# A change to a kernel

A Trainium2 kernel in Tile. Each change is traced through the code before it is run; then its result is given, and at the end why.

## The inputs

From the reference program:

~~~python
D_MODEL = 1024
BATCH = 1
SEQ = 512
DEPTH = 1
DEC_BATCH = 8
DEC_SEQ = 4
PAST_LEN = 4096
PAGE_SIZE = 128
H_A = 4
DK = 256
DV = 512
RET_CHUNK = 128
ROPE_BASE = 10000.0
GM_WIDTH = 1024
GM_GROUPS = 8
GM_GC = GM_WIDTH // GM_GROUPS
GM_CHUNK = 128
D_FF = 4 * D_MODEL
PLE_DIM = 256
EPS = 1e-6
Q_W = H_A * DK
V_W = H_A * DV
IN_SPLITS = (Q_W, Q_W, V_W, V_W, GM_WIDTH, GM_WIDTH, D_MODEL, D_MODEL)
IN_W = sum(IN_SPLITS)
kernel_name = "retnet_gmlp_gated_hybrid_step"
_drawn_inputs = setup_inputs
def setup_inputs(seed: int = 0) -> dict:
    key = jax.random.key(seed)
    ks = jax.random.split(key, 24)
    f = jnp.float32
    def nrm(k, shape, scale):
        return jax.random.normal(k, shape, f) * scale
    def gain(k, shape):
        return 1.0 + 0.05 * jax.random.normal(k, shape, f)
    return {
        "x_prompt": nrm(ks[0], (BATCH, SEQ, D_MODEL), 1.0),
        "x_sample": nrm(ks[1], (DEC_BATCH, DEC_SEQ, D_MODEL), 1.0),
        "p_prompt": nrm(ks[2], (DEPTH, BATCH, SEQ, PLE_DIM), 1.0),
        "p_sample": nrm(ks[3], (DEPTH, DEC_BATCH, DEC_SEQ, PLE_DIM), 1.0),
        "state_ret": nrm(ks[4], (DEPTH, DEC_BATCH, H_A, DK, DV), 0.1),
        "g_mix": gain(ks[5], (DEPTH, D_MODEL)),
        "w_in": nrm(ks[6], (DEPTH, D_MODEL, IN_W), D_MODEL ** -0.5),
        "g_ret": gain(ks[7], (DEPTH, V_W)),
        "w_s": nrm(ks[8], (DEPTH, GM_GROUPS, GM_CHUNK, GM_CHUNK), 0.5 * GM_CHUNK ** -0.5),
        "b_s": 1.0 + 0.01 * jax.random.normal(ks[9], (DEPTH, GM_GROUPS, GM_CHUNK), f),
        "g_gm": gain(ks[10], (DEPTH, GM_WIDTH)),
        "w_br_a": nrm(ks[11], (DEPTH, V_W, D_MODEL), V_W ** -0.5),
        "w_br_b": nrm(ks[12], (DEPTH, GM_WIDTH, D_MODEL), GM_WIDTH ** -0.5),
        "w_o": nrm(ks[13], (DEPTH, D_MODEL, D_MODEL), D_MODEL ** -0.5),
        "g_mlp": gain(ks[14], (DEPTH, D_MODEL)),
        "w_up": nrm(ks[15], (DEPTH, D_MODEL, D_FF), D_MODEL ** -0.5),
        "w_down": nrm(ks[16], (DEPTH, D_FF, D_MODEL), D_FF ** -0.5),
        "g_ple": gain(ks[17], (DEPTH, D_MODEL)),
        "w_pg": nrm(ks[18], (DEPTH, D_MODEL, D_MODEL), D_MODEL ** -0.5),
        "w_pp": nrm(ks[19], (DEPTH, PLE_DIM, D_MODEL), PLE_DIM ** -0.5),
        "g_final": gain(ks[20], (D_MODEL,)),
    }
def setup_inputs(seed=0):
    import zlib
    import numpy as np
    out = dict(_drawn_inputs(seed))
    spreads = {}
    factors = {}
    for name, (base, spread) in spreads.items():
        noise = np.random.default_rng([zlib.crc32(name.encode()), seed]).standard_normal(out[name].shape)
        drawn = base * np.exp(spread * noise) if base else spread * noise
        out[name] = __import__('jax').numpy.asarray(drawn.astype(out[name].dtype))
    for name, factor in factors.items():
        out[name] = (out[name] * factor).astype(out[name].dtype)
    return out
~~~

## The kernel

This version passes the check below. Parts that the changes do not touch are left out, as marked.

~~~python
from collections import deque
from contextlib import ExitStack
import concourse.bass as bass
import concourse.tile as tile
from concourse import mybir
from concourse.masks import make_identity
F32 = mybir.dt.float32
F32R = mybir.dt.float32r
AF = mybir.ActivationFunctionType
ALU = mybir.AluOpType
PSUM = bass.MemoryType.PSUM
P = 128
D = 1024
KD = D // P
LP = 512
NB = 8
LS = 4
NS = NB * LS
T = LP + NS
TH = T // 2
H = 4
DK = 256
DV = 512
PAST = 4096
EPS = 1e-6
GROUPS = 8
SLAB = 1024
N_SLOTS = 62
MORE = (7, 5)
ROOM1 = (4, 3, 0, 3)
ROOM2 = (1, 1, 1, 6)
# ... lines 32 to 38 stand in the diff
VALUES = (1, 2)
AHEAD = (2, 3, 4, 6, 8, 10, 11, 12)
STATE = (4, 5, 6, 8, 10, 12, 13, 14)
PROMPT_STATE = (2, 4)
PROMPT_OUTPUT = (9, 11, 16, 17)
END = (18, 19, 20, 22)
LAST = KD - 4
CHUNKS = ((0, 1), (1, 2), (3, 2), (5, 2), (7, 1))
G_MIX, G_MLP, G_PLE, G_FINAL, G_RET, G_GM = 0, 8, 16, 24, 32, 48
N_G = 56
class Slots:
# ... lines 50 to 52 left out
    def grow(self, pool, n):
        for _ in range(n):
            self.free.append(len(self.pools))
            self.pools.append(pool)
    def get(self, dtype=F32):
        i = self.free.popleft()
        self.count += 1
        t = self.pools[i].tile([P, T], dtype, tag=f"s{i}", name=f"s{i}_{self.count}")
        self.where[id(t)] = (i, t)
        return t
    def put(self, *tiles):
        for t in tiles:
            i, _ = self.where.pop(id(t))
            self.free.append(i)
def halves(ap):
    return ap.rearrange("p (a b) -> p a b", a=2)
def layer(tc, a, o):
    nc = tc.nc
    act, dve, pool, pe = nc.scalar, nc.vector, nc.gpsimd, nc.tensor
    with ExitStack() as ctx:
        enter = ctx.enter_context
        cp = enter(tc.tile_pool(name="const", bufs=1))
        wp = enter(tc.tile_pool(name="weights", bufs=4))
        sp = enter(tc.tile_pool(name="slots", bufs=1))
        head_pools = ExitStack()
        hp = head_pools.enter_context(tc.tile_pool(name="heads", bufs=1))
        psd = [head_pools.enter_context(tc.tile_pool(name="psd", bufs=2, space=PSUM))]
        psm = [head_pools.enter_context(tc.tile_pool(name="psm", bufs=4, space=PSUM))]
        slots = Slots(sp, N_SLOTS)
        get, put = slots.get, slots.put
        pending = []
        def later(n, fn):
            pending.append([n, fn])
        def chores(plan):
            for n, fn, *args in sorted(plan, key=lambda p: p[0]):
                later(n, lambda fn=fn, args=args: fn(*args))
        def tick():
# ... lines 90 to 93 left out
            for _, fn in due:
                fn()
        def split(hi, lo, src):
            act.copy(hi, src)
            dve.tensor_tensor(out=lo, in0=src, in1=hi.bitcast(F32), op=ALU.subtract)
        class Feed:
            def __init__(self):
                self.jobs, self.loaded, self.parts, self.steps = deque(), deque(), deque(), deque()
                self.raws, self.hls, self.busy, self.sums = [], [], 0, None
                self.limit = {"wide": 0, "small": 0, "slots": 2}
            def room(self, pool_, raws, hls, smalls, ahead):
                self.raws = [(pool_, raws)] * raws + self.raws
                self.hls = [(pool_, hls)] * hls + self.hls
                self.limit["wide"] += hls
                self.limit["small"] += smalls
                self.ahead, self.small_pool = ahead, pool_
                self.raw_turn, self.hl_turn = deque(self.raws), deque(self.hls)
            def plan(self, kind, *srcs):
                self.jobs.append((kind, srcs))
            def raw(self):
                pool_, n = self.raw_turn[0]
# ... lines 115 to 121 stand in the diff
                    if self.busy >= len(self.raws) or (fast and not self.limit["small"]):
                        return
                    if fast and self.sums is None:
                        self.sums = self.load_sums(*srcs)
                        continue
                    self.jobs.popleft()
                    if fast:
# ... lines 129 to 140 stand in the diff
                nc.sync.dma_start(t[:, 512:], s1[:, :512])
                pool.dma_start(t, s1, accum_op=ALU.add)
                return t
            def load_pair(self, s0, s1):
                v, t = self.raw(), self.sums
                self.sums = None
                w = self.small_pool.tile([P, 512], F32, tag="raw2", name="raw2", bufs=2)
# ... lines 148 to 160 stand in the diff
                split(t[:, :512], t[:, 512:], src)
                return [(t[:, :512], t[:, 512:])]
            def stay(self, src):
                part = []
                for i in range(2):
                    hi, lo = get(F32R), get(F32R)
                    split(hi[:, :512], lo[:, :512], src[:, i * 512 : (i + 1) * 512])
                    part.append((hi, lo))
                return part
            def expand(self, kind, tiles):
                def done(part, n):
                    self.busy -= n
                    return part
                if kind == "fast":
                    v, t, w = tiles
                    def sums():
                        part = self.wide(t)
                        dve.tensor_tensor(out=t[:, 512:], in0=t[:, 512:], in1=v[:, :512], op=ALU.add)
                        dve.tensor_tensor(out=t[:, :512], in0=t[:, 512:], in1=v[:, 512:], op=ALU.add)
                        return part
                    return [
                        ("wide", lambda: self.wide(v)),
                        ("wide", sums),
                        ("small", lambda: self.small(w)),
                        ("wide", lambda: done(self.wide(t), 2)),
# ... lines 186 to 192 stand in the diff
                        if not self.loaded:
                            self.load()
                        if not self.loaded:
                            return
                        self.steps.extend(self.expand(*self.loaded.popleft()))
                    what, fn = self.steps[0]
                    if sum(p[0] == what for p in self.parts) + held.get(what, 0) >= self.limit[what]:
                        return
                    self.steps.popleft()
                    self.parts.append((what, fn()))
            def take(self, **held):
                self.fill(self.ahead, **held)
                self.load()
                return self.parts.popleft()[1]
        feed = Feed()
        feed.room(wp, *ROOM1)
        def at(w, e):
            n = SLAB // len(w)
# ... lines 211 to 220 left out
        def dense(ps, parts, some=(0, 1), first=True, last=True):
            n = len(parts)
            for i, (wh, wl, xh, xl) in enumerate(parts):
                if i % 2 == 0:
                    tick()
                for j, (w, x) in enumerate(((wh, xh), (wh, xl), (wl, xh))):
                    for s in some:
                        pe.matmul(
# ... lines 229 to 231 left out
                            start=first and i == 0 and j == 0,
# ... lines 233 to 235 left out
        def tile_of(xs):
            w = feed.take()
            ps = Product()
            dense(ps, [(*at(w, k * P), *xs[k]) for k in range(KD)])
            return ps
        lo_half, hi_half = slice(0, TH), slice(TH, T)
        def operand_steps(x0, x1, plain=None):
            res, held, temps = {}, [], []
            def sums():
# ... lines 245 to 247 left out
                dve.scalar_tensor_tensor(
                    out=ta[:, hi_half], in0=ta[:, lo_half], scalar=-1.0, in1=x1[:, hi_half],
                    op0=ALU.mult, op1=ALU.subtract,
                )
            def more_sums():
                ta, tb = temps
                dve.tensor_tensor(out=tb[:, lo_half], in0=x1[:, hi_half], in1=x0[:, hi_half], op=ALU.subtract)
                dve.scalar_tensor_tensor(
                    out=tb[:, hi_half], in0=ta[:, hi_half], scalar=-1.0, in1=x1[:, lo_half],
                    op0=ALU.mult, op1=ALU.subtract,
                )
            def blocks():
                if plain is None:
                    b0, h1, l1 = get(F32R), get(F32R), get(F32R)
                    split(b0[:, lo_half], b0[:, hi_half], x0[:, lo_half])
                    split(h1, l1, x1)
                    held.extend((b0, h1, l1))
                    res["B00"] = b0[:, lo_half], b0[:, hi_half]
                else:
                    (h0, l0), (h1, l1) = plain
# ... lines 268 to 287 left out
        def fast_run(pairs):
            def go(ps, w, c, ops, name, first=False):
                tick()
                for k in range(4):
                    (wh, wl), (xh, xl) = at(w, c * 512 + k * P), ops[k][0][name]
                    for j, (a_, b_) in enumerate(((wh, xh), (wh, xl), (wl, xh))):
                        pe.matmul(ps, a_, b_, start=first and k == j == 0, stop=k == 3 and j == 2,
                                  skip_group_check=True)
            def begin(ops, **held):
                pa, w0 = bank("fa")[:, :TH], feed.take(**held)
                go(pa, w0, 0, ops, "B00", True)
                return pa, w0
            now = begin(pairs[0][0])
            for i, (ops, to) in enumerate(pairs):
                add = isinstance(to, tuple)
                pa, w0 = now
                t0, t1, out = get(), get(), Product()
                pb, pc = out.p
                act.copy(t0[:, lo_half], pa)
                w1 = feed.take(wide=1)
                go(pc, w1, 1, ops, "T1", True)
                if add:
                    x0, x1 = to
                    dve.tensor_tensor(out=x1[:, hi_half], in0=x1[:, hi_half], in1=pc, op=ALU.subtract)
                w3, w2 = feed.take(wide=2), feed.take(wide=2, small=1)
                go(pa, w2, 1, ops, "T2")
                act.copy(t0[:, hi_half], pa)
                if add:
                    dve.tensor_tensor(out=x0, in0=x0, in1=t0, op=ALU.add)
                go(pb, w0, 1, ops, "B10", True)
                go(pa, w1, 0, ops, "T3")
                act.activation(t1[:, hi_half], pa, AF.Copy, scale=-1.0)
                if not add:
                    dve.tensor_tensor(out=t1[:, hi_half], in0=t1[:, hi_half], in1=pc, op=ALU.subtract)
                    act.activation(t1[:, hi_half], t1[:, hi_half], to)
                if i + 1 < len(pairs):
                    now = begin(pairs[i + 1][0], wide=1, small=1)
                go(pa, [w3[0], w3[0]], 0, ops, "T4")
                if add:
                    act.activation(t1[:, lo_half], pa, AF.Copy, scale=-1.0)
                    dve.tensor_tensor(out=x1, in0=x1, in1=t1, op=ALU.add)
                else:
                    act.activation(t1[:, lo_half], pa, to, scale=-1.0)
                go(pc, w2, 0, ops, "B11")
                if add:
                    dve.tensor_tensor(out=halves(x0), in0=halves(x0), in1=out.all, op=ALU.add)
                    put(t0, t1)
                    yield to
                else:
                    dve.tensor_tensor(out=halves(t0), in0=halves(t0), in1=out.all, op=ALU.add)
                    act.activation(t0, t0, to)
                    yield t0, t1
        def first_two(xs, turns):
            w, ps = [feed.take(), feed.take(wide=1)], [Product(), Product()]
            for ks in turns:
                for i in range(2):
                    dense(ps[i], [(*at(w[i], k * P), *xs[k]) for k in ks], first=ks[0] == 0, last=ks[-1] == KD - 1)
            return ps
        def tiles_from(xs):
            yield from first_two(xs, (range(KD - 2), range(KD - 2, KD)))
            for _ in range(2, KD):
                yield tile_of(xs)
        def operand(t):
            hi, lo = get(F32R), get(F32R)
            split(hi, lo, t)
            put(t)
            return hi, lo
        def bank3(ps, pairs, rows=P):
            n = len(pairs)
# ... lines 357 to 369 stand in the diff
            both = two_banks("norm") if len(psd) > 1 and not single else None
            for j, (c0, c1) in enumerate(cols):
                ps = (both[:, j] if both is not None else bank("norm"))[:, : c1 - c0]
                for i, t in enumerate(totals):
                    pe.matmul(ps, ones, t[:, c0 - at0 : c1 - at0], start=i == 0, stop=i == len(totals) - 1)
                mean.append(ps)
            for (c0, c1), ps in zip(cols, mean):
                act.activation(r[:, c0:c1], ps, AF.Sqrt, bias=eps, scale=1.0 / n)
            c = slice(cols[0][0], cols[-1][1])
            dve.reciprocal(r[:, c], r[:, c])
            return r
        def scaled_split(src, g):
            hi, lo = get(F32R), get(F32R)
            act.activation(hi, src, AF.Copy, scale=g)
            dve.scalar_tensor_tensor(
                out=lo, in0=src, scalar=g, in1=hi.bitcast(F32), op0=ALU.mult, op1=ALU.subtract
            )
            return hi, lo
        def plan_branch_a(h):
            for m2 in range(4):
# ... lines 390 to 402 stand in the diff
            for k in range(8):
                feed.plan("plain", a[n][k])
        for n in ("w_up", "w_down"):
            for k in range(8):
                feed.plan("plain", a[n][k])
        def plan_up(f, ks):
            for k in ks:
                feed.plan("fast", a["w_up"][8 * f + k], a["w_up"][8 * f + k + 4])
        def plan_down(f):
            for k in range(0, 8, 2):
                feed.plan("fast", a["w_down"][8 * f + k], a["w_down"][8 * f + k + 1])
# ... lines 414 to 418 left out
        feed.plan("plain", a["w_pp"][0])
        plan_down(3)
        feed.plan("plain", a["w_pp"][1])
        for i in range(KD):
            feed.plan("stay" if i <= LAST else "plain", a["w_pg"][i])
        eps = cp.tile([P, 1], F32, tag="eps", name="eps")
        dve.memset(eps, EPS)
        gcols = cp.tile([P, N_G], F32, tag="gcols", name="gcols")
        nc.sync.dma_start(gcols, a["gcols"])
        ones = cp.tile([P, P], F32, tag="ones", name="ones")
        dve.memset(ones, 1.0)
        ps = bank("warm")
        for _ in range(WARM):
            pe.matmul(ps[:, :P], ones, ones, start=True, stop=True)
        warm = cp.tile([P, 1], F32, tag="warm", name="warm")
# ... lines 434 to 451 stand in the diff
        st_dec = cp.tile([P, H, 4], F32, tag="st_dec", name="st_dec")
        sts = cp.tile([96, H], F32, tag="sts", name="sts")
        maskb = cp.tile([96, NB], F32, tag="maskb", name="maskb")
        dsam = cp.tile([96, H, NS], F32, tag="dsam", name="dsam")
        fold = cp.tile([64, NS], F32, tag="fold", name="fold")
        for t, n in ((st_dec, "st_dec"), (sts, "sts"), (maskb, "maskb"), (dsam, "dsam"), (fold, "fold")):
            nc.sync.dma_start(t, a[n])
        ident = cp.tile([P, P], F32, tag="ident", name="ident")
# ... lines 460 to 468 stand in the diff
            return tile_of(xs)
        def times_r1(ps):
            t = get()
            dve.tensor_tensor(out=halves(t), in0=ps.all, in1=halves(r1s["r"]), op=ALU.mult)
            return t
        def copied(ps):
            t = get()
            act.copy(halves(t), ps.all)
            return t
        def halved(t):
            hi, lo = get(F32R), get(F32R)
            split(hi, lo, t)
            return t, hi, lo
        def pair():
            return [copied(next_in()) for _ in range(2)]
        new_xs = []
        def normalise(k):
            t = xs_raw[k]
            dve.scalar_tensor_tensor(out=t, in0=t, scalar=g(G_MIX, k), in1=r1s["r"], op0=ALU.mult, op1=ALU.mult)
            new_xs.append(operand(t))
# ... lines 489 to 492 left out
        def rotary(o1, o2, r=None):
            if r is not None:
                for t in (o1, o2):
                    dve.tensor_tensor(out=t, in0=t, in1=r, op=ALU.mult)
            b, d = get(), get()
            dve.tensor_tensor(out=d, in0=o1, in1=sin, op=ALU.mult)
            dve.tensor_tensor(out=o1, in0=o1, in1=cos, op=ALU.mult)
            dve.tensor_tensor(out=b, in0=o2, in1=sin, op=ALU.mult)
            dve.tensor_tensor(out=o2, in0=o2, in1=cos, op=ALU.mult)
            dve.tensor_tensor(out=o1, in0=o1, in1=b, op=ALU.subtract)
            dve.tensor_tensor(out=o2, in0=o2, in1=d, op=ALU.add)
            put(b, d)
        acc_a = [None] * KD
        def branch_a(h, ya):
            for m2 in range(4):
                w = feed.take()
                for i in range(2):
                    m = 2 * m2 + i
                    ps = Product()
                    dense(ps, [(*at(w, k * 256 + i * P), *ya[k]) for k in range(4)])
                    if h == 0:
                        acc_a[m] = get()
                    if h == 0:
                        act.copy(halves(acc_a[m]), ps.all)
                    else:
                        dve.tensor_tensor(out=halves(acc_a[m]), in0=halves(acc_a[m]), in1=ps.all, op=ALU.add)
            for y in ya:
                put(*y)
        class Head:
            pass
        def head_tables(c):
# ... lines 524 to 526 left out
            c.qmask = hp.tile([P, NB * NS], F32, tag="qmask", name="qmask")
            q.dma_start(c.qmask, a["qmask"][c.h])
        def queries(c, o1, o2):
            c.qs = hp.tile([P, 2, NS], F32, tag="qs", name="qs")
            c.q, c.qhl = [], []
            for i, t in enumerate((o1, o2)):
                pool.tensor_copy(c.qs[:, i], t[:, LP:])
                hi, lo = get(F32R), get(F32R)
                split(hi, lo, t)
                put(t)
                c.q.append((hi, lo))
            for i in range(2):
                f, hl = get(), get(F32R)
                f3 = f[:, :256].rearrange("p (b s) -> p b s", b=NB)
                hl3 = hl[:, :512].rearrange("p (b s) -> p b s", b=NB)
                dve.tensor_tensor(
                    out=f3,
                    in0=c.qs[:, i, None, :].to_broadcast([P, NB, NS]),
# ... lines 545 to 649 left out
        def state_ahead(c, b):
            km = hp.tile([96, DK], F32R, tag="km", name="km", bufs=2)
            act.activation(km, c.k3.bitcast(F32), AF.Copy, scale=maskb[:, b : b + 1])
            raw = hp.tile([P, 2, DV], F32, tag="state", name="state", bufs=STATES)
            nc.sync.dma_start(raw, a["state"][b, c.h].rearrange("(i p) v -> p i v", i=2))
            parts = []
# ... lines 656 to 660 left out
        def sample_state(c, b):
# ... lines 662 to 665 left out
            km, raw, parts = c.states.pop(b)
# ... lines 667 to 742 left out
        def gates(c):
            c.gate = []
            for m2 in range(2):
                for i in range(2):
                    ps, t = next_in(), get()
                    act.activation(halves(t), ps.all, AF.Sigmoid)
                    dve.scalar_tensor_tensor(
                        out=halves(t), in0=ps.all, scalar=g(G_RET, 4 * c.h + 2 * m2 + i), in1=halves(t),
                        op0=ALU.mult, op1=ALU.mult,
                    )
                    c.gate.append(t)
        before = None
        for h in range(H):
# ... lines 756 to 759 left out
            if h == 0:
                q = [copied(ps) for ps in first_two(xs, [(k,) for k in range(KD)])]
                start_norm()
                r = r1s["r"]
                chores([(2 * j, normalise, j) for j in range(KD)])
                k = [times_r1(next_in()) for _ in range(2)]
# ... lines 766 to 769 left out
            plan = [(n[0], rotary, *k), (n[1], keys, c, *k), (n[2], rotary, *q, r), (n[3], queries, c, *q)]
            n = KEYS[h > 0]
            plan += [(n[0], sample_keys, c), (n[1], keys_by_token, c, 0), (n[2], keys_by_token, c, 1)]
            plan += [(SCORES[h > 0] + j, scores, c, j) for j in range(4)]
            chores(plan)
            if before is not None:
                branch_a(before.h, before.ya)
            if h == H - 1:
# ... lines 778 to 780 left out
            plan = [(n, fn, c, *args) for n, fn, *args in (
# ... lines 782 to 785 left out
            for b in range(NB):
                plan += [(AHEAD[b], state_ahead, c, b), (STATE[b], sample_state, c, b)]
            chores(plan + [(END[3] + m, group_normed, c, m) for m in range(4)])
            gates(c)
            before = c
        gvt = [[None, None] for _ in range(5)]
        def gated_by_token(m, t):
            if m % 4 == 0:
                for x in gvt:
# ... lines 795 to 802 left out
            pe.transpose(pg2[:NS, :P], t[:, LP:], ident)
            put(t)
            cols = slice((m % 4) * P, (m % 4 + 1) * P)
            for j in range(4):
                act.copy(gvt[j][m // 4][:, cols], ps[:, j * P : (j + 1) * P])
            act.copy(gvt[4][m // 4][:NS, cols], pg2[:NS, :P])
        def tiles_in(fn):
            t2 = []
            for _ in range(2):
                ps, t = next_in(), get()
                act.activation(halves(t), ps.all, fn)
                t2.append(t)
            return t2
        x_ops = []
        def x_operands(k):
            x2 = get(), get()
            for i in range(2):
                m = k + 4 * i
                nc.sync.dma_start(x2[i], a["xT"][m * P : (m + 1) * P, :])
                dve.scalar_tensor_tensor(
                    out=x2[i], in0=x2[i], scalar=g(G_MIX, m), in1=r1s["r"], op0=ALU.mult, op1=ALU.mult
                )
            x_ops.append(operands(*x2, (xs[k], xs[k + 4])))
# ... lines 826 to 845 stand in the diff
            )
            pool.affine_select(
# ... lines 848 to 862 stand in the diff
                head_pools.close()
                psd.append(enter(tc.tile_pool(name="psd2", bufs=3, space=PSUM)))
                psm.append(enter(tc.tile_pool(name="psm2", bufs=2, space=PSUM)))
                wp2 = enter(tc.tile_pool(name="weights2", bufs=1))
                feed.room(wp2, *ROOM2)
                slots.grow(enter(tc.tile_pool(name="slots2", bufs=1)), MORE[0])
                gp = ExitStack()
                gm = gp.enter_context(tc.tile_pool(name="gmlp", bufs=1, side="right"))
                wst = gm.tile([P, GROUPS, P], F32, tag="wst", name="wst")
                wss = gm.tile([NS, GROUPS, NB, LS], F32, tag="wss", name="wss")
                bs = gm.tile([P, GROUPS, P], F32, tag="bs", name="bs")
# ... lines 874 to 892 stand in the diff
                c = slice(i * 512, (i + 1) * 512)
                pool.dma_start(ggm[i][:NS, :512], a["ggm"][:, c])
                dve.tensor_tensor(
                    out=ggm[i][:NS, :512], in0=ggm[i][:NS, :512], in1=gvt[4][i][:NS, :512], op=ALU.mult
# ... lines 897 to 911 stand in the diff
            both = two_banks("sp")
            ps, pg2 = both[:, 0], both[:, 1]
            for j in range(4):
                pe.matmul(ps[:, j * P : (j + 1) * P], gvt[j][m // 4][:, cols], wst[:, m], start=True, stop=True)
            pe.matmul(
                pg2[:, :NS], gvt[4][m // 4][:NS, cols], wss[:, m].rearrange("p b t -> p (b t)"), start=True, stop=True
            )
            t = get()
            dve.scalar_tensor_tensor(
# ... lines 921 to 923 left out
                in1=bs[:, m, None, :].to_broadcast([P, 4, P]),
                op0=ALU.mult,
                op1=ALU.add,
            )
            dve.scalar_tensor_tensor(
                out=t[:, LP:].rearrange("p (b n) -> p b n", b=NB),
                in0=pg2[:, :NS].rearrange("p (b n) -> p b n", b=NB),
                scalar=g(G_GM, m),
                in1=bs[:, m, None, :LS].to_broadcast([P, NB, LS]),
                op0=ALU.mult,
                op1=ALU.add,
# ... lines 935 to 942 stand in the diff
            put(*t2)
        for x in gvt:
            put(*x)
        gp.close()
        slots.grow(enter(tc.tile_pool(name="slots3", bufs=1, side="right")), MORE[1])
        def gated(m):
            yb[m] = operand(us[m])
        chores([(1 + 3 * m, gated, m) for m in range(KD)])
        for t2 in fast_run([(x_ops, AF.Sigmoid)] * 4):
# ... lines 952 to 954 left out
        for _, held in x_ops:
            put(*held)
        merged = []
        for m in range(KD):
            ps, t = tile_of(yb), get()
            dve.tensor_tensor(out=halves(t), in0=ps.all, in1=halves(sig_b[m]), op=ALU.mult)
            dve.tensor_tensor(out=t, in0=t, in1=acc_a[m], op=ALU.add)
            put(sig_b[m], acc_a[m])
            merged.append(operand(t))
        for x in yb:
            put(*x)
        hs, hg = [None] * KD, [None] * KD
        total = get()
        for m, ps in enumerate(tiles_from(merged)):
            x = hs[m] = get()
            nc.sync.dma_start(x, a["xT"][m * P : (m + 1) * P, :])
            dve.tensor_tensor(out=halves(x), in0=halves(x), in1=ps.all, op=ALU.add)
            hg[m] = scaled_split(x, g(G_MLP, m))
            add_square(total, x, m == 0)
# ... lines 974 to 976 left out
        def norm2():
            r2s["r"] = inverse_rms([total], D)
            put(total)
        def up(ps, k):
            t = get()
            if k < 2:
                act.activation(halves(t), ps.all, AF.Relu)
                if k == 0:
                    norm2()
                dve.tensor_tensor(out=t, in0=t, in1=r2s["r"], op=ALU.mult)
            else:
                dve.scalar_tensor_tensor(
                    out=halves(t), in0=ps.all, scalar=0.0, in1=halves(r2s["r"]), op0=ALU.max, op1=ALU.mult
                )
            act.activation(t, t, AF.Square)
            return operand(t)
        normed = []
        def normed_operands(k):
            x2 = get(), get()
            for i in range(2):
                m = k + 4 * i
                dve.scalar_tensor_tensor(
                    out=x2[i], in0=hs[m], scalar=g(G_MLP, m), in1=r2s["r"], op0=ALU.mult, op1=ALU.mult
                )
            normed.append(operands(*x2))
# ... lines 1002 to 1005 left out
        for k, ps in enumerate(tiles_from(hg)):
            mid.append(up(ps, k))
# ... lines 1008 to 1011 left out
        for m, ps in enumerate(tiles_from(mid)):
            if m < 2:
                normed_operands(m + 2)
            dve.tensor_tensor(out=halves(hs[m]), in0=halves(hs[m]), in1=ps.all, op=ALU.add)
# ... lines 1016 to 1019 left out
        def make_mid(f, k, t2):
# ... lines 1021 to 1024 left out
            for n, fn in enumerate(steps):
                later(n, fn)
                if n == 2:
                    later(n, lambda: put(*t2))
        def free(ops):
            for _, held in ops:
                put(*held)
        pes = []
        def embedded(i):
# ... lines 1034 to 1036 left out
            later(6, lambda: (split(hi, lo, t), put(t)))
            pes.append((hi, lo))
        ups = {f: [(normed, AF.Relu)] * 4 for f in mids}
        downs = {f: [(mids[f], (hs[2 * i], hs[2 * i + 1])) for i in range(4)] for f in mids}
        order = [("up", 1, k) for k in range(4)]
        for f in (1, 2):
            order += [("up", f + 1, 0)] + [("down", f, k) for k in range(4)] + [("up", f + 1, k) for k in range(1, 4)]
        run = fast_run([{"up": ups, "down": downs}[n][f][k] for n, f, k in order])
        for (n, f, k), t2 in zip(order, run):
            if n == "up":
# ... lines 1047 to 1050 left out
                if f == 3 and k == 1:
                    chores([(2, embedded, 0), (5, embedded, 1)])
            elif k == 3:
                free(mids[f])
                make_mid(f + 1, 0, spare.pop(f + 1))
        for _ in range(8):
# ... lines 1057 to 1059 left out
        def embeds():
            w = feed.take()
            for m in range(4):
                t, ps = get(), Product()
                dense(ps, [(*at(w, k * 512 + m * P), *pes[k]) for k in range(2)])
                act.copy(halves(t), ps.all)
                pps.append(t)
        embeds()
        hg = [None] * KD
        total = get()
        for i, t2 in enumerate(fast_run(downs[3])):
            for m in (2 * i, 2 * i + 1):
                hg[m] = scaled_split(hs[m], g(G_PLE, m))
                add_square(total, hs[m], m == 0)
# ... lines 1074 to 1077 left out
        wgs, r3, finish = [], None, None
        class Half:
            def __init__(self, area, i, s):
                self.p = {s: area[:, i, :TH]}
        def gate_tiles(s, ms, turns=(range(KD),)):
            areas = [two_banks("pg") for _ in range(0, len(ms), 2)]
            ws = []
            for m in ms:
                if s == 0:
                    wgs.append(feed.take(wide=max(0, m - LAST - 1)))
                ws.append(wgs[m])
            for ks in turns:
                for i, w in enumerate(ws):
                    dense(
                        Half(areas[i // 2], i % 2, s), [(*at(w, k * P), *hg[k]) for k in ks], (s,),
                        first=ks[0] == 0, last=ks[-1] == KD - 1,
                    )
            return areas
        quarters = [(i * TH // 2, (i + 1) * TH // 2) for i in range(4)]
        for s in range(2):
            half = slice(s * TH, (s + 1) * TH)
            order = [*range(KD)] if s == 0 else [*range(LAST + 1, KD), *range(LAST + 1)]
            todo, squares = [], None
            for i in range(0, KD, 2):
# ... lines 1102 to 1107 stand in the diff
                if r3 is None:
                    r3 = inverse_rms([total], D, single=True)
                    put(total)
                if finish:
                    finish()
                    finish = None
                end = s == 1 and i == KD - 2
                t, sq = get(), get()
                x2 = [(t[:, j * TH : (j + 1) * TH], sq[:, j * TH : (j + 1) * TH], m) for j, m in enumerate(ms)]
                if not end:
                    both = r3[:, None, half].to_broadcast([P, 2, TH])
                    dve.tensor_tensor(out=halves(t), in0=area, in1=both, op=ALU.mult)
                    act.activation(t, t, AF.Sigmoid)
                for j, (t1, sq1, m) in enumerate(x2):
# ... lines 1122 to 1128 stand in the diff
                        dve.tensor_tensor(out=t1[:, p], in0=t1[:, p], in1=pps[m][:, c], op=ALU.mult)
                        dve.tensor_tensor(out=hs[m][:, c], in0=hs[m][:, c], in1=t1[:, p], op=ALU.add)
                        if m == order[-1]:
                            dve.tensor_tensor(out=sq1[:, p], in0=hs[m][:, c], in1=hs[m][:, c], op=ALU.mult)
                        else:
                            act.activation(sq1[:, p], hs[m][:, c], AF.Square)
                put(t)
                if i == 0:
                    squares = sq
                elif i < KD - 2:
                    dve.tensor_tensor(out=squares, in0=squares, in1=sq, op=ALU.add)
                    put(sq)
                else:
                    dve.tensor_tensor(
                        out=squares[:, :TH], in0=squares[:, :TH], in1=squares[:, TH:], op=ALU.add
                    )
                    dve.tensor_tensor(out=squares[:, :TH], in0=squares[:, :TH], in1=sq[:, :TH], op=ALU.add)
                if s:
                    for m in ms:
# ... lines 1148 to 1151 left out
            def finish(s=s, half=half, squares=squares, sq=sq):
                scaled = {}
                for m in (2, 5):
                    scaled[m] = get()
                    act.activation(scaled[m][:, half], hs[m][:, half], AF.Copy, scale=g(G_FINAL, m))
# ... lines 1157 to 1161 left out
                for m0, n in CHUNKS:
                    yt = get()
                    y = yt[:, : n * TH].rearrange("p (m t) -> p m t", m=n)
                    for i in range(n):
                        m = m0 + i
                        if m in scaled:
                            dve.tensor_tensor(out=y[:, i], in0=scaled[m][:, half], in1=r4[:, half], op=ALU.mult)
                            put(scaled[m])
                        else:
                            dve.scalar_tensor_tensor(
                                out=y[:, i], in0=hs[m][:, half], scalar=g(G_FINAL, m), in1=r4[:, half],
                                op0=ALU.mult, op1=ALU.mult,
# ... lines 1174 to 1179 left out
def _tables(np):
# ... lines 1181 to 1185 left out
    gam = 1.0 - 2.0 ** (-5.0 - np.arange(H))
    p = np.arange(P)
    scale = DK**-0.5
    c = np.arange(LP)
    diff = c[None, :] - p[:, None]
    dtab = np.zeros((H, P, 640))
    dtab[:, :, P:] = np.where(diff >= 0, gam[:, None, None] ** np.maximum(diff, 0), 0.0) * scale
    st = gam[None, :, None] ** (LP - 1 - P * np.arange(4)[None, None, :] - p[:, None, None]) * scale
    s = np.arange(NS)
    r = np.arange(96) % NS
    sts = gam[None, :] ** (LS - 1 - r % LS)[:, None] * scale
    maskb = (r[:, None] // LS == np.arange(NB)[None, :]) * 1.0
    qm = (s[None, :] // LS == np.arange(NB)[:, None]) * gam[:, None, None] ** (s % LS + 1)
    qmask = np.broadcast_to(qm.reshape(H, 1, NB * NS), (H, P, NB * NS))
    same = (r[:, None] // LS == s[None, :] // LS) & (r[:, None] <= s[None, :])
    same &= (np.arange(96) // NS != 1)[:, None]
    dsam = np.where(same[:, None, :], gam[None, :, None] ** np.maximum(s[None, :] - r[:, None], 0)[:, None, :], 0.0)
    fold = np.concatenate([np.eye(NS), np.eye(NS)])
# ... lines 1204 to 1215 left out
def kernel(**inputs):
# ... lines 1217 to 1225 left out
    w_in = x["w_in"][0]
# ... lines 1227 to 1267 left out
~~~

## The check

Each version is built for the chip and then run in the instruction-level simulator with its race detector on. The run must end, and the outputs must be finite and agree with the reference within bounds. A version can fail by a data race, a semaphore race, a deadlock, NaN or inf, wrong values, a read of memory that it has not written, or a refusal by the build. The simulator fills memory that was never written with NaN and refuses most reads of bytes that still belong to an earlier tile. Tile gives a tile its slot at its first write; tiles of one tag take their slots in the order in which the code first writes them, while other ready work may be reordered; a deadlock over slots is found when the kernel is built.

## Change 1, to the kernel above

~~~diff
--- before.py
+++ after.py
@@ -32,7 +32,6 @@
 DMA_SCRATCH = 4096
 STATES = 5
 WARM = 12
-FIRST = (0, 4)
 QK = ((7, 8, 9, 10), (0, 2, 4, 7))
 KEYS = ((11, 16, 17), (11, 21, 22))
 SCORES = (16, 16)
@@ -115,7 +114,22 @@
                 self.raw_turn.rotate(-1)
                 self.busy += 1
                 return pool_.tile([P, SLAB], F32, tag="raw", name="raw", bufs=n)
-            def load(self, pieces=1):
+            def begin(self, n):
+                self.first = []
+                for _ in range(n):
+                    _, srcs = self.jobs.popleft()
+                    hl = self.hl()
+                    self.first.append((self.raw(), hl, srcs[0]))
+                    self.parts.append(("wide", [(hl[:, :SLAB], hl[:, SLAB:])]))
+            def piece(self, i):
+                c, d = (slice(i * SLAB // 4 + e, (i + 1) * SLAB // 4 + e) for e in (0, SLAB))
+                for t, hl, src in self.first:
+                    nc.sync.dma_start(t[:, c], src[:, c])
+                for t, hl, src in self.first:
+                    split(hl[:, c], hl[:, d], t[:, c])
+                if i == 3:
+                    self.busy -= len(self.first)
+            def load(self):
                 while self.jobs:
                     kind, srcs = self.jobs[0]
                     fast = kind == "fast"
@@ -129,12 +143,8 @@
                         self.loaded.append((kind, self.load_pair(*srcs)))
                         continue
                     t = self.raw()
-                    for i in range(pieces):
-                        c = slice(i * SLAB // pieces, (i + 1) * SLAB // pieces)
-                        nc.sync.dma_start(t[:, c], srcs[0][:, c])
+                    nc.sync.dma_start(t, srcs[0])
                     self.loaded.append((kind, [t]))
-                    if pieces > 1:
-                        return
             def load_sums(self, s0, s1):
                 t = self.raw()
                 nc.sync.dma_start(t[:, :512], s0[:, :512])
@@ -148,13 +158,13 @@
                 nc.sync.dma_start(v, s0)
                 nc.sync.dma_start(w, s1[:, 512:])
                 return v, t, w
-            def wide(self, src, pieces=1):
+            def hl(self):
                 pool_, n = self.hl_turn[0]
                 self.hl_turn.rotate(-1)
-                t = pool_.tile([P, 2 * SLAB], F32R, tag="hl", name="hl", bufs=n)
-                for i in range(pieces):
-                    c, d = (slice(i * SLAB // pieces + e, (i + 1) * SLAB // pieces + e) for e in (0, SLAB))
-                    split(t[:, c], t[:, d], src[:, c])
+                return pool_.tile([P, 2 * SLAB], F32R, tag="hl", name="hl", bufs=n)
+            def wide(self, src):
+                t = self.hl()
+                split(t[:, :SLAB], t[:, SLAB:], src)
                 return [(t[:, :SLAB], t[:, SLAB:])]
             def small(self, src):
                 t = self.small_pool.tile([P, SLAB], F32R, tag="hl2", name="hl2", bufs=self.limit["small"])
@@ -186,7 +196,7 @@
                     ]
                 if kind == "stay":
                     return [("slots", lambda: done(self.stay(tiles[0]), 1))]
-                return [("wide", lambda: done(self.wide(tiles[0], 2 if kind == "halves" else 1), 1))]
+                return [("wide", lambda: done(self.wide(tiles[0]), 1))]
             def fill(self, n, **held):
                 while len(self.parts) < n:
                     if not self.steps:
@@ -357,13 +367,14 @@
             for i, (c, ah, al, bh, bl) in enumerate(pairs):
                 for j, (u, v) in enumerate(((ah, bh), (ah, bl), (al, bh))):
                     pe.matmul(ps[:rows, c], u, v, start=i == 0 and j == 0, stop=i == n - 1 and j == 2)
-        def add_square(total, src, first):
+        pin = tc.keep_in_program_order
+        def add_square(total, src, first, order=lambda ins: ins):
             if first:
-                act.activation(total, src, AF.Square)
+                order(act.activation(total, src, AF.Square))
             else:
                 t = get()
-                act.activation(t, src, AF.Square)
-                dve.tensor_tensor(out=total, in0=total, in1=t, op=ALU.add)
+                order(act.activation(t, src, AF.Square))
+                order(dve.tensor_tensor(out=total, in0=total, in1=t, op=ALU.add))
                 put(t)
         def inverse_rms(totals, n, cols=((0, TH), (TH, T)), at0=0, single=False):
             r, mean = get(), []
@@ -390,13 +401,12 @@
                 feed.plan("plain", a["w_br_a"][4 * h + m2])
         for h in range(H):
             for i in range(12):
-                feed.plan("halves" if h == 0 and i < 2 else "plain", a["w_in"][12 * h + i])
+                feed.plan("plain", a["w_in"][12 * h + i])
                 if h and i == 3:
                     plan_branch_a(h - 1)
         for i in range(48, 56):
             feed.plan("plain", a["w_in"][i])
-            if i == 51:
-                plan_branch_a(H - 1)
+        plan_branch_a(H - 1)
         for i in range(56, 80, 2):
             feed.plan("fast", a["w_in"][i], a["w_in"][i + 1])
         for n in ("w_br_b", "w_o"):
@@ -434,18 +444,18 @@
         act.activation(warm, eps, AF.Sqrt)
         def g(base, k):
             return gcols[:, base + k : base + k + 1]
+        feed.begin(2)
         xs_raw, xs = [], []
         for k in range(KD):
             t = get()
             nc.sync.dma_start(t, a["xT"][k * P : (k + 1) * P, :])
             xs_raw.append(t)
             xs.append(scaled_split(t, g(G_MIX, k)))
-            if k in FIRST:
-                feed.load(2)
-            if k == 1:
-                feed.fill(1)
-            if k == FIRST[1] + 1:
-                feed.fill(2)
+            if k % 2 == 0:
+                feed.piece(k // 2)
+        total = get()
+        for k in range(KD):
+            add_square(total, xs_raw[k], k == 0, pin)
         cos, sin = get(), get()
         nc.sync.dma_start(cos, a["cos"])
         nc.sync.dma_start(sin, a["sin"])
@@ -460,9 +470,6 @@
         make_identity(nc, ident)
         r1s = {}
         def start_norm():
-            total = get()
-            for k in range(KD):
-                add_square(total, xs_raw[k], k == 0)
             r1s["r"] = inverse_rms([total], D)
             put(total)
         def next_in():
@@ -826,20 +833,15 @@
             put(*x2)
             if k == 3:
                 put(r1s["r"])
-        def after(t, x):
-            act.copy(t[:1, :1], x[:1, :1])
-        def spatial_weights(x):
-            after(wst[:, 0], x)
-            nc.sync.dma_start(wst, a["wsT"])
+        def spatial_weights():
+            pin(nc.sync.dma_start(wst, a["wsT"]))
             pool.affine_select(
                 out=wst, in_=wst, pattern=[[0, GROUPS], [1, P]], base=0, channel_multiplier=-1,
                 compare_op=ALU.is_ge, fill=0.0,
             )
-        def sample_weights(x):
-            after(bs[:, 0], x)
-            nc.sync.dma_start(bs, a["bs"])
-            after(wss[:, 0, 0], x)
-            nc.sync.dma_start(wss, a["wsS"])
+        def sample_weights():
+            pin(nc.sync.dma_start(bs, a["bs"]))
+            pin(nc.sync.dma_start(wss, a["wsS"]))
             pool.affine_select(
                 out=wss, in_=wss, pattern=[[0, GROUPS], [4, NB], [1, LS]], base=0, channel_multiplier=-1,
                 compare_op=ALU.is_ge, fill=0.0,
@@ -848,15 +850,14 @@
                 out=wss, in_=wss, pattern=[[0, GROUPS], [-4, NB], [0, LS]], base=0, channel_multiplier=1,
                 compare_op=ALU.is_ge, fill=0.0,
             )
-        def statistics(i):
-            for j in range(5):
-                n = P if j < 4 else NS
-                dve.bn_stats(out=stats[:n, j, i], in_=gvt[j][i][:n, :512])
+        def statistics(i, j):
+            n = P if j < 4 else NS
+            pin(dve.bn_stats(out=stats[:n, j, i], in_=gvt[j][i][:n, :512]))
         def moments():
             for j in range(5):
                 n = P if j < 4 else NS
                 dve.bn_aggr(out=mv[:n, j], in_=stats[:n, j])
-            act.activation(mv[:, :, 1], mv[:, :, 1], AF.Sqrt, bias=eps, scale=1.0)
+            pin(act.activation(mv[:, :, 1], mv[:, :, 1], AF.Sqrt, bias=eps, scale=1.0))
             dve.reciprocal(mv[:, :, 1], mv[:, :, 1])
         for m in range(0, KD, 2):
             if m == 4:
@@ -874,19 +875,19 @@
                 stats = gm.tile([P, 5, 2, 6], F32, tag="bn", name="bn")
                 mv = gm.tile([P, 5, 2], F32, tag="mv", name="mv")
                 dve.memset(mv, 1.0)
-                branch_a(before.h, before.ya)
                 chores([(1 + 4 * k, x_operands, k) for k in range(4)])
+                spatial_weights()
             for i, t in enumerate(tiles_in(AF.Gelu)):
                 later(2 * i + 2, lambda m=m + i, t=t: gated_by_token(m, t))
             if m == 4:
-                later(2, lambda: statistics(0))
+                chores([(3 + 2 * j, statistics, 0, j) for j in range(5)])
         def layer_norm(j):
             n = P if j < 4 else NS
             for i in range(2):
                 x = gvt[j][i][:n, :512]
-                dve.tensor_scalar(
+                pin(dve.tensor_scalar(
                     out=x, in0=x, scalar1=mv[:n, j, 0:1], scalar2=mv[:n, j, 1:2], op0=ALU.subtract, op1=ALU.mult
-                )
+                ))
         def sample_gates():
             ggm = get(), get()
             for i in range(2):
@@ -897,15 +898,6 @@
                 )
                 pool.dma_start(o["gm_v"][:, c], ggm[i][:NS, :512])
             put(*ggm)
-        us = []
-        chores([(7, statistics, 1), (9, moments)] + [(12 + 3 * j, layer_norm, j) for j in range(5)])
-        later(26, sample_gates)
-        for u2 in fast_run([(x_ops, AF.Gelu)] * 4):
-            us += u2
-            if len(us) == 2:
-                spatial_weights(us[0])
-            if len(us) == 4:
-                sample_weights(us[2])
         yb = [None] * KD
         def spatial(m):
             cols = slice((m % 4) * P, (m % 4 + 1) * P)
@@ -935,8 +927,16 @@
             )
             dve.tensor_tensor(out=us[m], in0=t, in1=us[m], op=ALU.mult)
             put(t)
+        sample_weights()
+        chores([(5 + j // 2, statistics, 1, j) for j in range(5)] + [(8, moments)])
+        chores([(9 + j, layer_norm, j) for j in range(5)])
+        branch_a(before.h, before.ya)
+        later(6, sample_gates)
+        us = []
+        for u2 in fast_run([(x_ops, AF.Gelu)] * 4):
+            us += u2
+            chores([(1 + 3 * i, spatial, len(us) - 2 + i) for i in range(2)])
         sig_b = []
-        chores([(1 + 3 * m, spatial, m) for m in range(KD)])
         for m, t2 in enumerate(fast_run([(x_ops, AF.Sigmoid)] * 4)):
             for i in range(2):
                 dve.tensor_tensor(out=acc_a[2 * m + i], in0=acc_a[2 * m + i], in1=t2[i], op=ALU.mult)
@@ -1102,6 +1102,8 @@
                 ms = order[i : i + 2]
                 if s == 0 and i == 0:
                     todo = list(gate_tiles(s, order[:4], (range(KD - 2), range(KD - 2, KD))))
+                elif s and i == KD - 2:
+                    todo = [*gate_tiles(s, ms[:1]), *gate_tiles(s, ms[1:])]
                 elif not todo:
                     todo = gate_tiles(s, ms)
                 area = todo.pop(0)[:, :, :TH]
@@ -1122,7 +1124,8 @@
                     for c0, c1 in quarters[2:] if end and j else ((s * TH, (s + 1) * TH),):
                         c, p = slice(c0, c1), slice(c0 - s * TH, c1 - s * TH)
                         if end:
-                            dve.tensor_tensor(out=t1[:, p], in0=area[:, j, p], in1=r3[:, c], op=ALU.mult)
+                            ps = todo[0] if j else area
+                            dve.tensor_tensor(out=t1[:, p], in0=ps[:, 0, p], in1=r3[:, c], op=ALU.mult)
                             act.activation(t1[:, p], t1[:, p], AF.Sigmoid)
                             if j and c1 == T:
                                 act.activation(warm, t1[:, TH - 1 : TH], AF.Sqrt)
~~~

### Trace

**Step 1. Hunks in order.**
- `FIRST` is removed.
- `Feed.begin`/`piece` are added. They touch tags `raw` and `hl`, `busy`, `parts` and `jobs`. `load` loses its pieces.
- `wide` is split into `hl()` plus `wide`, and the kind "halves" is gone.
- `pin = tc.keep_in_program_order` is added, and `add_square` gains an order argument.
- `plan_branch_a(H - 1)` moves behind `w_in` tiles 48 to 55.
- The head loop calls `begin(2)`, then `piece(0..3)`. The sum of squares moves up from `start_norm`.
- `spatial_weights`/`sample_weights` lose the `after` writes and pin their DMAs (`wst`, `bs`, `wss`). `statistics` is split by j.
- `branch_a` for the last head moves behind the m loop. The chores for statistics, moments, layer_norm and spatial get new ticks.
- The last gate pair takes two PSUM areas.

**Step 2. `begin` and `piece`.** `feed.begin(2)` follows all the `plan` calls, so the first two jobs are `w_in[0]` and `w_in[1]`. `srcs[0]` is right for the tuple `(kind, srcs)`. ROOM1 gives 4 raws and 3 hls; two of each are taken, with `busy` = 2. `if k % 2 == 0: feed.piece(k // 2)` gives i = 0, 1, 2, 3 at k = 0, 2, 4, 6.

For i = 0 the columns are c = 0:256 and d = 1024:1280. For i = 3 they are c = 768:1024 and d = 1792:2048. The union covers all 2048 columns of `hl` and all 1024 of the raw tile, each raw piece being loaded before its split. Could a matmul read an unsplit column? The parts are first taken in `first_two`, after k = 7. At i = 3 `busy` returns to 0. The name `hl` does not collide with `hls` or `hl_turn`.

**Step 3. First takes.** `take()` fills to ahead = 3. Two wide parts are present, below the limit 3, so a third `hl` is made from job 2, and the first is popped. `take(wide=1)` then sees 2 + 1 >= 3 and returns without making a fourth. Three buffers hold three tiles, and no deadlock arises. `load` now stops on `busy >= len(self.raws)`, and no remaining printed call passes `pieces`.

**Step 4. Sum of squares.** `total = get()` and eight `add_square(..., pin)` stand after the loads of `xs_raw` and before `normalise` rewrites them, which is queued only at h == 0 after `start_norm()`. Does `start_norm` see the right `total`? It reads the enclosing name; later `total = get()` lines run after its only printed call. `k == 0` writes `total` whole before the first add. About 26 slots are in use of 62. The Trainium skill does not say what `keep_in_program_order` does beyond its name. If it only adds edges that follow program order, no cycle can arise with the data dependencies, since these point the same way.

**Step 5. Feed order.** The m loop consumes 4 × 2 = 8 tiles: 48 to 55. Then `branch_a(before.h, before.ya)` takes four tiles, then `fast_run` takes the fast jobs. The plan is 48..55, four `w_br_a`, then fast from 56. The two agree. After ROOM2 there are 4 wide; a take with 3 left fills one more before popping, and the preceding `w` has been consumed in program order. The rotation hands out the oldest buffer.

**Step 6. Ticks of the statistics.** A `tile_of` has 8 parts, so 4 ticks; `tiles_in` gives 8. `gated_by_token(2)` and `(3)` are queued after m = 2 at 2 and 4, so they run inside m = 4's tiles. `statistics(0, j)` comes at 3, 5, 7, 9, 11 after m = 4: three in m = 6's tiles, the last two at ticks 1 and 3 of `branch_a`. All read complete `gvt[j][0]`.

After m = 6, gated 6 and 7 run at 2 and 4. `statistics(1, j)` runs at 5, 5, 6, 6, 7, after gated 7. `moments` at 8 follows `statistics(0, 4)` at 3 and `statistics(1, 4)` at 7. `layer_norm` runs at 9 to 13. `branch_a` has 8 products of 4 parts, 2 ticks each: 16 ticks. So layer_norm ends within it, and `sample_gates` comes 6 ticks into the fast run, reading a finished `gvt[4]`. The tick body is left out; countdown is assumed from its use.

**Step 7. Spatial.** After each yield two entries of `us` exist, and spatial(len − 2) and (len − 1) come at 1 and 4. A fast pair holds 7 ticks (T1, T2, B10, T3, next B00, T4, B11), so both run in the next pair; 6 and 7 run in the first Sigmoid pair. `us[m]`, `wst`, `wss`, `bs` and the normalised `gvt` are written before that in program order. `gp.close()` stands after the Sigmoid loop. `two_banks("sp")` may fall between `Product()` and its first matmul, but the slot goes by first write, so the order stays consistent.

**Step 8. Weights without `after`.** Is `wst` read before it is written? `pin(nc.sync.dma_start(wst, a["wsT"]))` writes it whole before `affine_select`. The call is at m == 4, after the `wst` tile was made. Its bytes may have belonged to the head pools closed above, so the DMA waits on their release, which depends on earlier instructions only. `bs` and `wss` are likewise written whole before use. Removing the small ACT writes loses only a delay.

**Step 9. Slots.** `ya` (8) now lives to the end of the m loop. At x_operands(3), as far as visible: xs 16, built operands about 16, gvt 10, acc_a 8, ya 8, r 1, x2 2, temporaries 2, one t. That is 64 against 62 + 7 = 69; cos and sin would make 66. The operand builder is partly left out, so the sum is approximate, but it shows no overrun. In the Gelu run `ya` is already free, and spatial adds one.

**Step 10. Last gate pair.** At s = 1 the order is 5, 6, 7, 0, 1, 2, 3, 4; at i = 6 `ms` = [3, 4], and `todo` is empty since each earlier pair popped its one area. Two calls with one m each give two areas, both using index 0. `area` is the first and `todo[0]` the second. `ps[:, 0, p]` reads the first area for j = 0 and the second for j = 1, both inside TH = 272 columns that `Half(areas[0], 0, s)` wrote. Bank 1 of each area is never written; is it read? `if not end` guards the whole-area product, so no. psd2 holds 3 double areas: one earlier plus two. The PSUM page allows a VectorE instruction one tensor input from PSUM, and `r3` is in SBUF. The weights of 3 and 4 are "stay" parts still held.

A bank conflict? The Trainium skill describes a collision when two engines touch one bank × quadrant at once. Tile 4's matmuls are in another bank from the one VectorE reads for tile 3, which separates them.

**Step 11. Weighing.** No printed line leads to a failure. The riskiest new access is spatial's read of the normalised `gvt` and of `wst`, now inside the Gelu run. It is closed by `chores([(9 + j, layer_norm, j) for j in range(5)])` ending at tick 13 of `branch_a`'s 16. Residual risk lies in the slot count and the pin's meaning. The forecast is a pass.

Verdict before the run: it passes the check (chance of passing: 83 in 100).

### Result

The version passed the check. It also gave the right result on a Trainium2 chip.

## Why change 1 passed

A near version read memory that it had not written, or went out of bounds:

~~~text
RuntimeError: Attempt to read data for sbuf tensor raw_94 (id: 10) accessed memory that's uninitialized
~~~

From that version to this one (the hunks that bear on the fault; one other is left out):

~~~diff
--- before.py
+++ after.py
@@ -118,11 +118,16 @@
                 self.first = []
                 for _ in range(n):
-                    kind, srcs = self.jobs.popleft()
-                    self.first.append((self.raw(), srcs[0]))
-                    self.loaded.append((kind, [self.first[-1][0]]))
-            def piece(self, i, queue):
-                c = slice(i * SLAB // 4, (i + 1) * SLAB // 4)
-                for t, src in self.first:
-                    queue.dma_start(t[:, c], src[:, c])
+                    _, srcs = self.jobs.popleft()
+                    hl = self.hl()
+                    self.first.append((self.raw(), hl, srcs[0]))
+                    self.parts.append(("wide", [(hl[:, :SLAB], hl[:, SLAB:])]))
+            def piece(self, i):
+                c, d = (slice(i * SLAB // 4 + e, (i + 1) * SLAB // 4 + e) for e in (0, SLAB))
+                for t, hl, src in self.first:
+                    nc.sync.dma_start(t[:, c], src[:, c])
+                for t, hl, src in self.first:
+                    split(hl[:, c], hl[:, d], t[:, c])
+                if i == 3:
+                    self.busy -= len(self.first)
             def load(self):
                 while self.jobs:
@@ -154,11 +159,11 @@
                 nc.sync.dma_start(w, s1[:, 512:])
                 return v, t, w
-            def wide(self, src, pieces=1):
+            def hl(self):
                 pool_, n = self.hl_turn[0]
                 self.hl_turn.rotate(-1)
-                t = pool_.tile([P, 2 * SLAB], F32R, tag="hl", name="hl", bufs=n)
-                for i in range(pieces):
-                    c, d = (slice(i * SLAB // pieces + e, (i + 1) * SLAB // pieces + e) for e in (0, SLAB))
-                    split(t[:, c], t[:, d], src[:, c])
+                return pool_.tile([P, 2 * SLAB], F32R, tag="hl", name="hl", bufs=n)
+            def wide(self, src):
+                t = self.hl()
+                split(t[:, :SLAB], t[:, SLAB:], src)
                 return [(t[:, :SLAB], t[:, SLAB:])]
             def small(self, src):
@@ -192,5 +197,5 @@
                 if kind == "stay":
                     return [("slots", lambda: done(self.stay(tiles[0]), 1))]
-                return [("wide", lambda: done(self.wide(tiles[0], 4 if kind == "pieces" else 1), 1))]
+                return [("wide", lambda: done(self.wide(tiles[0]), 1))]
             def fill(self, n, **held):
                 while len(self.parts) < n:
@@ -448,7 +453,5 @@
             xs.append(scaled_split(t, g(G_MIX, k)))
             if k % 2 == 0:
-                feed.piece(k // 2, nc.sync)
-            if k == 0:
-                feed.fill(2)
+                feed.piece(k // 2)
         total = get()
         for k in range(KD):
~~~

The easiest place to break was the new loading of the first two weight tiles in quarters, spread over the `xs` loop. `begin` allocates both raw tiles before any byte arrives, and `piece` runs at k = 0, 2, 4 and 6.

What keeps it right is that `piece` pairs each quarter's DMA with its own split: `nc.sync.dma_start(t[:, c], src[:, c])`, then `split(hl[:, c], hl[:, d], t[:, c])` with the same `c`. The four calls cover raw columns 0 to 1024 and both halves of `hl`. `begin` puts views of the whole, still unwritten `hl` tiles into `self.parts`, and the first printed take, in `first_two`, follows the loop.

The near version put the raw tiles into `self.loaded` and called `feed.fill(2)` at k = 0, when only `piece(0, nc.sync)` had run. `fill` expanded both tiles at once, and `wide` with 4 pieces split columns 256 to 1024, whose DMAs the code issues only at k = 2, 4 and 6. Dependencies follow program order, so those reads had no earlier write to wait for. The message, an uninitialized read of `raw_94`, fits that; the tile is likely one of these two. The rule comes from the check and the message: most reads need an earlier write of those bytes in the same tile.

The trace in hindsight. The forecast was right. Step 2 decided it: quarters 0:256 to 768:1024 each loaded before their split, and the parts taken only after k = 7. Recounted, no step that the verdict rests on is false. Step 1 misplaces `begin(2)` in "the head loop": it stands before the loop that loads `xs`, and the `piece` calls stand in that loop, as step 2 has it. Step 11 ranked the spatial reads as riskiest, whereas the near version failed in the code of step 2, which the trace had closed.

Step 6 assumed the countdown in the left-out `tick` body, step 4 guessed the meaning of `keep_in_program_order`, and step 9 estimated "built operands about 16" with the builder partly left out. The pass settles that the slots suffice in the build and that the pins cause no deadlock; the run on the chip also gave the right result.

To carry over. When a load is cut into pieces issued over a loop, check that every consumer of a piece stands in program order after that piece's own DMA, and that nothing expands the whole tile before the last piece.
